# A change to a kernel

A Trainium2 kernel in Tile. Each change is traced through the code before it is run; then its result is given, and at the end why.

## The reference

~~~python
import jax, jax.numpy as jnp
from jax import lax
import numpy as np
D_MODEL = 2048
BATCH = 1
SEQ = 512
DEPTH = 1
CHUNK = 64
QBLOCK = 128
FOX_HEADS = 16
FOX_HEAD_DIM = 64
FOX_WIDTH = FOX_HEADS * FOX_HEAD_DIM
MLA_HEADS = 8
MLA_NOPE_DIM = 128
MLA_ROPE_DIM = 64
MLA_V_DIM = 128
MLA_Q_LORA = 512
MLA_KV_LORA = 256
MLA_QK_DIM = MLA_NOPE_DIM + MLA_ROPE_DIM
MLA_WIDTH = MLA_HEADS * MLA_V_DIM
ROPE_THETA = 10000.0
D_FF = 4 * D_MODEL
LN_EPS = 1e-5
RMS_EPS = 1e-6
N_ADA = 6
IN_SPLITS = (3 * FOX_WIDTH, FOX_HEADS, MLA_Q_LORA, MLA_KV_LORA, MLA_ROPE_DIM, D_MODEL, D_MODEL)
D_IN = sum(IN_SPLITS)
kernel_name = 'hybrid_fox_mla_sqrelu_block'
def layer_norm(x, g, b):
    xf = x.astype(jnp.float32)
    mu = jnp.mean(xf, axis=-1, keepdims=True)
    var = jnp.mean(jnp.square(xf - mu), axis=-1, keepdims=True)
    y = (xf - mu) * lax.rsqrt(var + LN_EPS)
    return (y * g + b).astype(x.dtype)
def rms_norm(x, g):
    xf = x.astype(jnp.float32)
    y = xf * lax.rsqrt(jnp.mean(jnp.square(xf), axis=-1, keepdims=True) + RMS_EPS)
    return (y * g).astype(x.dtype)
def rope_tables(seq_len):
    pos = jnp.arange(seq_len, dtype=jnp.float32)
    inv_freq = ROPE_THETA ** (-jnp.arange(0, MLA_ROPE_DIM, 2, dtype=jnp.float32) / MLA_ROPE_DIM)
    ang = pos[:, None] * inv_freq[None, :]
    return jnp.cos(ang), jnp.sin(ang)
def apply_rope(x, cos, sin):
    half = x.shape[-1] // 2
    x1, x2 = x[..., :half], x[..., half:]
    cos = cos.astype(x.dtype)
    sin = sin.astype(x.dtype)
    return jnp.concatenate([x1 * cos - x2 * sin, x1 * sin + x2 * cos], axis=-1)
def to_blocks(t):
    b, s = t.shape[0], t.shape[1]
    return t.reshape(b, s // QBLOCK, QBLOCK, *t.shape[2:]).swapaxes(0, 1)
def from_blocks(t):
    t = t.swapaxes(0, 1)
    return t.reshape(t.shape[0], t.shape[1] * t.shape[2], *t.shape[3:])
def fox_attention(q, k, v, log_f):
    b, s, h, dh = q.shape
    nb = s // QBLOCK
    scale = dh ** -0.5
    cum = jnp.cumsum(log_f, axis=1)
    cum_k = cum.transpose(0, 2, 1)
    k_pos = jnp.arange(s)
    def one_block(args):
        i, q_i, c_i = args
        logits = jnp.einsum('bqhd,bkhd->bhqk', q_i, k, preferred_element_type=jnp.float32) * scale
        logits = logits + (c_i.transpose(0, 2, 1)[..., :, None] - cum_k[..., None, :])
        q_pos = i * QBLOCK + jnp.arange(QBLOCK)
        mask = k_pos[None, :] <= q_pos[:, None]
        logits = jnp.where(mask, logits, -jnp.inf)
        p = jax.nn.softmax(logits, axis=-1).astype(v.dtype)
        return jnp.einsum('bhqk,bkhd->bqhd', p, v)
    out = lax.map(one_block, (jnp.arange(nb), to_blocks(q), to_blocks(cum)))
    return from_blocks(out)
def mla_attention(q_nope, q_rope, k_nope, k_rope, v):
    b, s, h, _ = q_nope.shape
    nb = s // QBLOCK
    scale = MLA_QK_DIM ** -0.5
    k_chunk = jnp.arange(s) // CHUNK
    def one_block(args):
        i, qn, qr = args
        logits = (jnp.einsum('bqhd,bkhd->bhqk', qn, k_nope, preferred_element_type=jnp.float32)
                  + jnp.einsum('bqhr,bkr->bhqk', qr, k_rope, preferred_element_type=jnp.float32)) * scale
        q_chunk = (i * QBLOCK + jnp.arange(QBLOCK)) // CHUNK
        mask = k_chunk[None, :] <= q_chunk[:, None]
        logits = jnp.where(mask, logits, -jnp.inf)
        p = jax.nn.softmax(logits, axis=-1).astype(v.dtype)
        return jnp.einsum('bhqk,bkhd->bqhd', p, v)
    out = lax.map(one_block, (jnp.arange(nb), to_blocks(q_nope), to_blocks(q_rope)))
    return from_blocks(out)
def token_mixers(u, w_in, b_forget, g_q_norm, w_q_up, g_kv_norm, w_kv_up, w_branch_fox, w_branch_mla, w_out):
    b, s, _ = u.shape
    proj = u @ w_in
    cuts = [int(v) for v in np.cumsum(IN_SPLITS)[:-1]]
    qkv, f_logit, c_q, c_kv, k_rope, g_fox, g_mla = jnp.split(proj, cuts, axis=-1)
    qkv = qkv.reshape(b, s, 3, FOX_HEADS, FOX_HEAD_DIM)
    log_f = jax.nn.log_sigmoid(f_logit.astype(jnp.float32) + b_forget.astype(jnp.float32))
    y_fox = fox_attention(qkv[:, :, 0], qkv[:, :, 1], qkv[:, :, 2], log_f).reshape(b, s, FOX_WIDTH)
    q = (rms_norm(c_q, g_q_norm) @ w_q_up).reshape(b, s, MLA_HEADS, MLA_QK_DIM)
    kv = (rms_norm(c_kv, g_kv_norm) @ w_kv_up).reshape(b, s, MLA_HEADS, MLA_NOPE_DIM + MLA_V_DIM)
    cos, sin = rope_tables(s)
    q_nope = q[..., :MLA_NOPE_DIM]
    q_rope = apply_rope(q[..., MLA_NOPE_DIM:], cos[:, None, :], sin[:, None, :])
    k_rope = apply_rope(k_rope, cos, sin)
    k_nope = kv[..., :MLA_NOPE_DIM]
    v = kv[..., MLA_NOPE_DIM:]
    y_mla = mla_attention(q_nope, q_rope, k_nope, k_rope, v).reshape(b, s, MLA_WIDTH)
    merged = jax.nn.sigmoid(g_fox) * (y_fox @ w_branch_fox) + jax.nn.sigmoid(g_mla) * (y_mla @ w_branch_mla)
    return merged @ w_out
def setup_inputs(seed: int = 0) -> dict:
    key = jax.random.key(seed)
    ks = jax.random.split(key, 24)
    beta = (8.0 * DEPTH) ** -0.25
    f32 = jnp.float32
    def nrm(k, shape, fan_in, mult=1.0):
        return jax.random.normal(k, shape, f32) * (fan_in ** -0.5) * mult
    def gain(k, shape):
        return 1.0 + 0.02 * jax.random.normal(k, shape, f32)
    def bias(k, shape):
        return 0.02 * jax.random.normal(k, shape, f32)
    return {
        'x': jax.random.normal(ks[0], (BATCH, SEQ, D_MODEL), f32),
        'c': jax.random.normal(ks[1], (BATCH, D_MODEL), f32),
        'w_ada': nrm(ks[2], (DEPTH, D_MODEL, N_ADA * D_MODEL), D_MODEL),
        'b_ada': bias(ks[3], (DEPTH, N_ADA * D_MODEL)),
        'w_in': nrm(ks[4], (DEPTH, D_MODEL, D_IN), D_MODEL),
        'b_forget': jax.random.uniform(ks[5], (DEPTH, FOX_HEADS), f32, minval=1.0, maxval=5.0),
        'g_q_norm': gain(ks[6], (DEPTH, MLA_Q_LORA)),
        'w_q_up': nrm(ks[7], (DEPTH, MLA_Q_LORA, MLA_HEADS * MLA_QK_DIM), MLA_Q_LORA),
        'g_kv_norm': gain(ks[8], (DEPTH, MLA_KV_LORA)),
        'w_kv_up': nrm(ks[9], (DEPTH, MLA_KV_LORA, MLA_HEADS * (MLA_NOPE_DIM + MLA_V_DIM)), MLA_KV_LORA),
        'w_branch_fox': nrm(ks[10], (DEPTH, FOX_WIDTH, D_MODEL), FOX_WIDTH),
        'w_branch_mla': nrm(ks[11], (DEPTH, MLA_WIDTH, D_MODEL), MLA_WIDTH),
        'w_out': nrm(ks[12], (DEPTH, D_MODEL, D_MODEL), D_MODEL, beta),
        'ln1_g': gain(ks[13], (DEPTH, D_MODEL)),
        'ln1_b': bias(ks[14], (DEPTH, D_MODEL)),
        'w_mlp_up': nrm(ks[15], (DEPTH, D_MODEL, D_FF), D_MODEL),
        'w_mlp_down': nrm(ks[16], (DEPTH, D_FF, D_MODEL), D_FF, beta),
        'ln2_g': gain(ks[17], (DEPTH, D_MODEL)),
        'ln2_b': bias(ks[18], (DEPTH, D_MODEL)),
    }
def reference(x, c, w_ada, b_ada, w_in, b_forget, g_q_norm, w_q_up, g_kv_norm, w_kv_up,
              w_branch_fox, w_branch_mla, w_out, ln1_g, ln1_b, w_mlp_up, w_mlp_down, ln2_g, ln2_b):
    alpha = (2.0 * DEPTH) ** 0.25
    for l in range(DEPTH):
        mod = jax.nn.silu(c) @ w_ada[l] + b_ada[l]
        shift1, scale1, gate1, shift2, scale2, gate2 = jnp.split(mod[:, None, :], N_ADA, axis=-1)
        u = x * (1.0 + scale1) + shift1
        mix = token_mixers(u, w_in[l], b_forget[l], g_q_norm[l], w_q_up[l], g_kv_norm[l], w_kv_up[l],
                           w_branch_fox[l], w_branch_mla[l], w_out[l])
        x = layer_norm(alpha * x + gate1 * mix, ln1_g[l], ln1_b[l])
        u2 = x * (1.0 + scale2) + shift2
        h = jnp.square(jax.nn.relu(u2 @ w_mlp_up[l])) @ w_mlp_down[l]
        x = layer_norm(alpha * x + gate2 * h, ln2_g[l], ln2_b[l])
    return x
_drawn_inputs = setup_inputs
def setup_inputs(seed=0):
    import zlib
    import numpy as np
    out = dict(_drawn_inputs(seed))
    spreads = {}
    factors = {'g_q_norm': 8.0,
     'w_q_up': 3.512,
     'g_kv_norm': 8.0,
     'ln1_g': 2.758,
     'ln1_b': 2.81,
     'ln2_g': 2.83,
     'ln2_b': 2.843}
    for name, (base, spread) in spreads.items():
        noise = np.random.default_rng([zlib.crc32(name.encode()), seed]).standard_normal(out[name].shape)
        drawn = base * np.exp(spread * noise) if base else spread * noise
        out[name] = __import__('jax').numpy.asarray(drawn.astype(out[name].dtype))
    for name, factor in factors.items():
        out[name] = (out[name] * factor).astype(out[name].dtype)
    return out
~~~

## The kernel

This version passes the check below. Parts that the changes do not touch are left out, as marked.

~~~python
import math
from contextlib import ExitStack
import numpy as np
import concourse.bass as bass
import concourse.tile as tile
from concourse import mybir
from concourse._compat import with_exitstack
F32 = mybir.dt.float32
F32R = mybir.dt.float32r
BF16 = mybir.dt.bfloat16
AF = mybir.ActivationFunctionType
ALU = mybir.AluOpType
AX = mybir.AxisListType
P = 128
S = 512
D = 2048
KT = D // P
NT = S // P
# ... lines 19 to 29 left out
RB = 3
# ... lines 31 to 36 left out
OFF_GA = 3920
# ... lines 38 to 67 left out
def f(t):
    return t.bitcast(F32)
# ... lines 70 to 95 left out
):
    nc = tc.nc
    PSUM = bass.MemoryType.PSUM
    def pool(name, bufs=1, side="left", space=None):
        st = ExitStack()
        kw = {} if space is None else {"space": space}
        if space is None:
            kw["side"] = side
        p = st.enter_context(tc.tile_pool(name=name, bufs=bufs, reuse_waits="tile", **kw))
        return p, st
    def dram(shape, name):
        return tc.dram_tile(list(shape), F32, name=name)
    gate_d = [dram([P, S], f"gate_d{i}") for i in range(2 * KT)]
    ada_d = [dram([1, 512], f"ada_d{i}") for i in range(8)]
    cum_d = dram([FH, S], "cum_d")
    cp, st_c = pool("const")
    ctx.callback(st_c.close)
    wp, st_w = pool("w")
    ctx.callback(st_w.close)
    ps, st_ps = pool("ps", space=PSUM)
    cc = cp.tile([P, 4 * P], F32, name="cc")
    nc.sync.dma_start(cc, const_f[:, 0 : 4 * P])
    ident = cc[:, 0:P]
    tri = cc[:, P : 2 * P]
    ones = cc[:, 2 * P : 3 * P]
# ... lines 121 to 126 left out
    cols = cp.tile([P, P], F32, name="cols")
    cols2 = cp.tile([P, 8], F32, name="cols2")
    g1c, b1c = cols[:, 96:112], cols[:, 112:128]
    csil = cp.tile([P, KT], F32, name="csil")
    sh2 = cp.tile([P, KT], F32, name="sh2")
    sc2 = cp.tile([P, KT], F32, name="sc2")
    ga2 = cp.tile([P, KT], F32, name="ga2")
    ba2 = cp.tile([P, KT], F32, name="ba2")
    bfb = cp.tile([P, FH], F32, name="bfb")
    b_row = b_ada[0:1, :]
    def bank(name, tag="m", bufs=2, pl=None):
        return (pl or ps).tile([P, 512], F32, name=name, tag=tag, bufs=bufs)
    def gbanks(name, pl=None):
        return [bank(f"{name}_{j}", "g", 6, pl) for j in range(4)]
    def wload(src, nk, ncol, heads=None, out=None):
        raw = wp.tile([P, 1024], F32, name="raw", tag="raw", bufs=RB)
        rv = raw[:, : nk * ncol].rearrange("p (k c) -> p k c", k=nk)
        nc.sync.dma_start(rv, src.rearrange("(k p) c -> p k c", p=P))
        whs, wls = [], []
        for k in range(nk):
            if out is None:
# ... lines 148 to 151 left out
            if heads is None:
                parts = [(rv[:, k], hi, lo)]
            else:
                nh, a, b = heads
                s4 = rv[:, k].rearrange("p (h c) -> p h c", h=nh)
                parts = []
                for o0, c0, cw in ((0, 0, a), (nh * a, a, b)):
                    d = [t[:, o0 : o0 + nh * cw].rearrange("p (h c) -> p h c", h=nh) for t in (hi, lo)]
                    parts.append((s4[:, :, c0 : c0 + cw], d[0], d[1]))
            for r_, h_, l_ in parts:
                nc.scalar.copy(h_, r_)
                nc.vector.tensor_sub(l_, r_, f(h_))
            whs.append(hi)
            wls.append(lo)
# ... lines 166 to 170 left out
    def group_fm(w, c0, ncol, acts, kts, name, done, pl=None, first=True, last=True, hold=None):
        hold = {} if hold is None else hold
        def step(i):
            if i == 0 and first:
                hold["b"] = gbanks(name, pl)
            ka, kb = kts[i], kts[i + 1]
            wh, wl = wload(w[ka * P : (kb + 1) * P, c0 : c0 + ncol], 2, ncol)
            fin = last and i + 2 == len(kts)
            todo = [(j, kk) for j in range(4) for kk in range(2)]
            if i + 2 < len(kts):
                todo.sort(key=lambda z: z[1])
            for j, kk in todo:
                ah, al = acts[(ka, kb)[kk]]
                cs = slice(j * P, (j + 1) * P)
                mm3(
                    hold["b"][j], wh[kk][:, cs], wl[kk][:, cs], ah, al,
                    first and i + kk == 0, fin and kk == 1,
                )
            if fin:
                done(hold["b"])
        return [lambda i=i: step(i) for i in range(0, len(kts), 2)]
    def group_tm(w, c0, ncol, acts, kts, name, done, pl=None, toks=range(NT), spread=1):
        hold = {}
        n = len(kts)
        def step(i):
            if i == 0:
                hold["b"] = [bank(f"{name}_{t}", "g", 6, pl) for t in toks]
                hold["w"] = []
            ka, kb = kts[i], kts[i + 1]
            hold["w"].append((i, *wload(w[ka * P : (kb + 1) * P, c0 : c0 + ncol], 2, ncol)))
            if i // 2 >= n // 2 - spread and i + 2 < n:
                return
            todo = [(b_, ic, kk) for b_ in range(len(toks)) for ic in range(len(hold["w"])) for kk in range(2)]
            if i + 2 < n:
                todo.sort(key=lambda z: z[1:])
            for b_, ic, kk in todo:
                i0, wh, wl = hold["w"][ic]
                ah, al = acts[kts[i0 + kk] - kts[0]]
                cs = slice(toks[b_] * P, (toks[b_] + 1) * P)
                mm3(
                    hold["b"][b_][:, :ncol], ah[:, cs], al[:, cs], wh[kk], wl[kk],
                    i0 + kk == 0, i0 + kk == n - 1,
                )
            hold["w"] = []
            if i + 2 == n:
                done(hold["b"])
        return [lambda i=i: step(i) for i in range(0, n, 2)]
    def merge(*lists):
        order = sorted((((i + 0.5) / len(l), n, i) for n, l in enumerate(lists) for i in range(len(l))))
        for _, n, i in order:
            lists[n][i]()
    def rstd(pl, v, n, tag):
        y = pl.tile([P, n], F32, name=f"rs_y_{tag}")
        t = pl.tile([P, n], F32, name=f"rs_t_{tag}")
        nc.scalar.activation(y, v, AF.Ln)
        nc.scalar.activation(y, y, AF.Exp, scale=-0.5)
        nc.vector.tensor_mul(t, y, y)
        nc.vector.tensor_mul(t, t, v)
        nc.vector.tensor_scalar(t, t, -0.5, 1.5, ALU.mult, ALU.add)
# ... lines 230 to 232 left out
    qT = [qk_p.tile([P, S], F32, name=f"qT{i}") for i in range(8)]
    kT = [qk_p.tile([P, S], F32, name=f"kT{i}") for i in range(8)]
    up_, st_u = pool("u", side="right")
    u = [
        (up_.tile([P, S], F32R, name=f"uh{k}"), up_.tile([P, S], F32R, name=f"ul{k}"))
        for k in range(KT)
    ]
    ap_, st_a = pool("ada", side="right")
    sp, st_s = pool("start", side="right")
    craw = sp.tile([P, KT], F32, name="craw")
    nc.sync.dma_start(craw, c.rearrange("b (p k) -> (b p) k", p=P))
    rows = sp.tile([P, P], F32, name="rows")
    nc.gpsimd.dma_start(rows[0:96, :], b_ada.rearrange("b (n p) -> (b n) p", p=P))
    nc.gpsimd.dma_start(rows[96:112, :], ln1_g.rearrange("b (n p) -> (b n) p", p=P))
    nc.gpsimd.dma_start(rows[112:128, :], ln1_b.rearrange("b (n p) -> (b n) p", p=P))
    rows2 = sp.tile([8, P], F32, name="rows2")
    nc.gpsimd.dma_start(rows2[0:4, :], g_q_norm.rearrange("b (n p) -> (b n) p", p=P))
    nc.gpsimd.dma_start(rows2[4:6, :], g_kv_norm.rearrange("b (n p) -> (b n) p", p=P))
# ... lines 251 to 281 stand in the diff
        pm = bank(n)
        for j in range(w // P):
            nc.tensor.matmul(
                pm[:, j : j + 1], acc[:, j * P : (j + 1) * P], ones[:, 0:1], start=True, stop=True
            )
        return pm
    xT = [sp.tile([P, S], F32, name=f"xT{k}") for k in range(KT)]
    xv = x[0].rearrange("(t p) f -> p t f", p=P)
    blocks = [(0, 2), (2, 4), (4, 8), (8, 12), (12, 16)]
    def x_step(kb):
        xs = sp.tile([P, NT, 2 * P], F32, name="xs", tag="xs", bufs=2)
        nc.sync.dma_start(xs, xv[:, :, kb * P : (kb + 2) * P])
        for kk in range(2):
            px = bank(f"px{kb + kk}")
            for t in range(NT):
                nc.tensor.transpose(px[:, t * P : (t + 1) * P], xs[:, t, kk * P : (kk + 1) * P], ident)
            nc.scalar.copy(xT[kb + kk], px)
    def mod_steps(bi):
        ka, kb = blocks[bi]
        w = (kb - ka) * P
# ... lines 302 to 308 stand in the diff
            nc.vector.scalar_tensor_tensor(
                scb[:, :nk], pm[:, :nk], 1.0, cols[:, KT + ka : KT + kb], ALU.add, ALU.add
            )
            pm = gemv_cols(hh[0], w, f"pmh{bi}")
            shb = sp.tile([P, 4], F32, name="shb", tag="shb", bufs=2)
# ... lines 314 to 321 stand in the diff
        return steps, finish
    def qk_steps(bi):
        ka, kb = blocks[bi]
        steps = []
        for g in range(4):
            def done(banks, g=g):
                scale = -0.125 if g < 2 else 1.0
                for j, dst in enumerate((qT + kT)[4 * g : 4 * g + 4]):
                    if bi == 0:
                        nc.scalar.activation(dst, banks[j], AF.Copy, scale=scale)
                    elif j % 2 == 0:
                        tmp = sp.tile([P, S], F32, name="tmp", tag="tmp", bufs=2)
                        nc.scalar.activation(tmp, banks[j], AF.Copy, scale=scale)
                        nc.gpsimd.tensor_add(dst, dst, tmp)
                    else:
                        nc.vector.scalar_tensor_tensor(dst, banks[j], scale, dst, ALU.mult, ALU.add)
            steps += group_fm(w_in[0], g * 512, 512, u, list(range(ka, kb)), f"qk{bi}_{g}", done)
# ... lines 339 to 344 stand in the diff
            steps, fin = mod_steps(bi + 1)
            merge(qk_steps(bi), steps)
            fin()
        else:
            merge(qk_steps(bi))
    st_s.close()
    st_a.close()
    vp, st_v = pool("v")
    v = vp.tile([P, NT, FW], F32, name="v")
# ... lines 354 to 366 left out
    tp, st_t = pool("lat_tmp", side="right")
    at = [tp.tile([P, 896], F32, name=f"at{t}") for t in range(NT)]
    zf = tp.tile([P, NT, FH], F32, name="zf")
    ss = tp.tile([P, 2, NT], F32, name="ss")
    all_k = list(range(KT))
    for g, (c0, cw) in enumerate(((0, 348), (348, 346), (694, 346))):
        def v_done(banks, g=g, c0=c0, cw=cw):
            for t in range(NT):
                if g < 2:
                    nc.scalar.copy(v[:, t, c0 : c0 + cw], banks[t][:, :cw])
                else:
                    nc.scalar.copy(v[:, t, c0:FW], banks[t][:, : FW - c0])
                    nc.vector.tensor_add(zf[:, t, :], banks[t][:, FW - c0 : cw], bfb)
        merge(group_tm(w_in[0], OFF_V + c0, cw, u, all_k, f"v{g}", v_done))
    for g in range(2):
        def a_done(banks, g=g):
            for t in range(NT):
                nc.scalar.copy(at[t][:, 416 * g : 416 * (g + 1)], banks[t][:, :416])
        merge(group_tm(w_in[0], OFF_CQ + 416 * g, 416, u, all_k, f"a{g}", a_done))
# ... lines 386 to 401 left out
    pcum = bank("pcum")
    for t in range(NT):
        for j in range(t + 1):
            nc.tensor.matmul(
                pcum[:, t * FH : (t + 1) * FH], tri if j == t else ones, zf[:, j, :],
# ... lines 407 to 411 left out
    pct = bank("pct")
    for t in range(NT):
        nc.tensor.transpose(pct[0:FH, t * P : (t + 1) * P], cum[:, t, :], ident)
# ... lines 415 to 422 left out
    nc.vector.tensor_scalar(ss[:, 0, :], ss[:, 0, :], 1.0 / QL, RMS_EPS, ALU.mult, ALU.add)
    nc.vector.tensor_scalar(ss[:, 1, :], ss[:, 1, :], 1.0 / KVL, RMS_EPS, ALU.mult, ALU.add)
# ... lines 425 to 430 left out
    for k in range(6):
        pt = bank(f"lt{k}")
        for t in range(NT):
            nc.tensor.transpose(pt[:, t * P : (t + 1) * P], at[t][:, k * P : (k + 1) * P], ident)
        dh, dl = cq[k] if k < 4 else ckv[k - 4]
        gcol = cols2[:, k : k + 1]
        nc.scalar.activation(dh, pt, AF.Copy, scale=gcol)
        nc.vector.scalar_tensor_tensor(dl, pt, gcol, f(dh), ALU.mult, ALU.subtract)
    def apply_rope(pl, src, pr, name):
        nc.tensor.matmul(pr, rotm, src, start=True, stop=True)
        t = pl.tile([P, S], F32, name=f"{name}_t", tag="db", bufs=2)
        nc.vector.tensor_mul(t, pr, sinT)
        nc.vector.tensor_mul(src, src, cosT)
        nc.vector.tensor_add(src, src, t)
    pkr = bank("pkr")
    for t in range(NT):
        nc.tensor.transpose(pkr[:, t * P : (t + 1) * P], at[t][:, 768:896], ident)
    kr = tp.tile([P, S], F32, name="kr")
    nc.scalar.copy(kr, pkr)
    apply_rope(tp, kr, bank("pkr2"), "kr")
    nc.scalar.copy(krh, kr)
    nc.vector.tensor_sub(krl, kr, f(krh))
# ... lines 453 to 491 stand in the diff
    st_a.close()
    st_g.close()
    st_u.close()
# ... lines 495 to 514 stand in the diff
        tr = bank(f"{name}_tr", tag="tr", bufs=2, pl=psa)
        for j in range(i + 1):
            nc.tensor.transpose(tr[:, j * P : (j + 1) * P], pt[:, j * P : (j + 1) * P], ident)
        for j0 in range(0, i + 1, 2):
            if j0 == i:
                sv = tr[:, j0 * P : (j0 + 1) * P]
                dh, dl = (t[slot][:, PT_OFF[j0] : PT_OFF[j0] + P] for t in (PTH, PTL))
            else:
                b0, step = ((i - 1) * P, 3 * P) if j0 == 0 else (PT_OFF[2], 2 * P)
                sv = tr[:, j0 * P : (j0 + 2) * P].rearrange("p (j q) -> p j q", j=2)
# ... lines 525 to 528 left out
            nc.scalar.copy(dh, sv)
            nc.vector.tensor_sub(dl, sv, f(dh))
    def pv(vh, vl, slot, name):
        o = bank(f"{name}_pv", tag="pv", bufs=1, pl=psa)
        for j in range(NT):
            c0 = min(j, 2) * P
            pc_ = slice(PT_OFF[j], PT_OFF[j] + S - c0)
            mm3(o[:, c0:S], vh[:, j, :], vl[:, j, :], PTH[slot][:, pc_], PTL[slot][:, pc_], j == 0, j == NT - 1)
        return o
    def fox_prep(pr):
        kh = fp.tile([P, S], F32R, name=f"kh{pr}", tag="kh", bufs=2)
        kl = fp.tile([P, S], F32R, name=f"kl{pr}", tag="kl", bufs=2)
        nc.scalar.copy(kh, kT[pr])
        nc.vector.tensor_sub(kl, kT[pr], f(kh))
        vh = fp.tile([P, NT, P], F32R, name=f"vh{pr}", tag="vh", bufs=2)
        vl = fp.tile([P, NT, P], F32R, name=f"vl{pr}", tag="vl", bufs=2)
        vs = v[:, :, pr * P : (pr + 1) * P]
        nc.scalar.copy(vh, vs)
        nc.gpsimd.tensor_sub(vl, vs, f(vh))
        return kh, kl, vh, vl
    fox_state = {}
    def fox_units(h):
        pr, par = divmod(h, 2)
        rows_ = slice(RD * par, RD * (par + 1))
        qh, ql = qz[par]
        def prep():
            if par == 0:
                fox_state[pr] = fox_prep(pr)
            nc.scalar.copy(qh[rows_, :], qT[pr][rows_, :])
            nc.vector.tensor_sub(ql[rows_, :], qT[pr][rows_, :], f(qh[rows_, :]))
            ck = fp.tile([P, S], F32, name=f"ck{h}", tag="ck", bufs=2)
            nc.sync.dma_start(ck, cum_d[h : h + 1, :].broadcast_to([P, S]))
            fox_state["ck", h] = ck
        def scores(i):
            kh, kl, _, _ = fox_state[pr]
# ... lines 564 to 566 left out
            nm = f"f{h}_{i}"
            db = fp.tile([P, S], F32, name=f"{nm}_db", tag="db", bufs=2)
            nc.gpsimd.tensor_add(db[:, :n], ck[:, :n], ncum[:, i, h : h + 1].broadcast_to([P, n]))
            sc = bank(f"{nm}_sc", tag="sc", bufs=2, pl=psa)
            qs = slice(i * P, (i + 1) * P)
            mm3(sc[:, :nn], qh[:, qs], ql[:, qs], kh[:, :nn], kl[:, :nn], True, False)
            nc.tensor.matmul(sc[:, qs], identb, mask_fox, start=False, stop=True)
            pt = fp.tile([P, S], F32, name=f"{nm}_p", tag="p", bufs=PB)
            mx = fp.tile([P, 1], F32, name=f"{nm}_mx", tag="mx", bufs=6)
            nc.vector.tensor_tensor_reduce(
                pt[:, :n], sc[:, :n], db[:, :n], 1.0, HUGE, ALU.add, ALU.min, accum_out=mx
            )
            return pt, mx, pt[:, :n]
        def tail(slot):
            _, _, vh, vl = fox_state[pr]
# ... lines 582 to 590 stand in the diff
            for j in range(3):
                for kk in range(2):
                    ah, al = cq[k0 + kk]
# ... lines 594 to 604 stand in the diff
        for j in range(2):
            rows_ = slice(RD * j, RD * (j + 1))
# ... lines 607 to 625 stand in the diff
                ov = o[:, (t - t0) * 256 : (t - t0 + 1) * 256]
                for kk in range(2):
                    ts_ = slice(t * P, (t + 1) * P)
                    mm3(
                        ov, ckv[kk][0][:, ts_], ckv[kk][1][:, ts_], wh[kk][:, 256:512], wl[kk][:, 256:512],
                        kk == 0, kk == 1,
                    )
            dh = vmh[:, t0 : t0 + 2].rearrange("p t h c -> p (t h c)")
# ... lines 634 to 646 stand in the diff
            sc = bank(f"{nm}_sc", tag="sc", bufs=2, pl=psa)
            qs = slice(i * P, (i + 1) * P)
            mm3(sc[:, :nn], qn[j][0][:, qs], qn[j][1][:, qs], kn[j][0][:, :nn], kn[j][1][:, :nn], True, False)
            mm3(sc[:, :nn], qrz[j][0][:, qs], qrz[j][1][:, qs], krh[:, :nn], krl[:, :nn], False, False)
            nc.tensor.matmul(sc[:, qs], identb, mask_mla, start=False, stop=True)
            pt = fp.tile([P, S], F32, name=f"{nm}_p", tag="p", bufs=PB)
            mx = fp.tile([P, 1], F32, name=f"{nm}_mx", tag="mx", bufs=6)
# ... lines 654 to 669 stand in the diff
        nonlocal step_no
        step_no += 1
        while pend and (pend[0][0] <= step_no or force):
            pend.pop(0)[1]()
    def later(lag, fn):
        pend.append((step_no + lag, fn))
        pend.sort(key=lambda z: z[0])
    nh = 0
    for kind, n_ in order:
        if kind == "up":
# ... lines 680 to 685 left out
        for i in range(NT):
            advance()
            pt, mx, src = scores(i)
            n = (i + 1) * P
            rsum = fp.tile([P, 1], F32, name=f"{hn}_{i}_rs", tag="rsum", bufs=6)
            nc.scalar.activation(pt[:, :n], src, AF.Exp, bias=mx, scale=-1.0, accum_out=rsum)
            def norm(pt=pt, rsum=rsum, n=n, nm=f"{hn}_{i}"):
                rinv = fp.tile([P, 1], F32, name=f"{nm}_ri", tag="rinv", bufs=6)
                nc.vector.reciprocal(rinv, rsum)
                nc.vector.tensor_scalar_mul(pt[:, :n], pt[:, :n], rinv)
            later(LAG[0], norm)
            later(LAG[1], lambda pt=pt, i=i, slot=slot, nm=f"{hn}_{i}": p_transpose(pt, i, slot, nm))
        later(LAG[2], lambda tail=tail, slot=slot: tail(slot))
    advance(True)
    st_f.close()
    st_psa.close()
    ps, st_ps = pool("ps2", space=PSUM)
    ctx.callback(st_ps.close)
# ... lines 704 to 717 stand in the diff
        (mp.tile([P, S], F32R, name=f"mgh{k}"), mp.tile([P, S], F32R, name=f"mgl{k}")) for k in range(KT)
    ]
    psl["p"] = ps
# ... lines 721 to 726 stand in the diff
            for j in range(4):
                s1 = bp.tile([P, S], F32, name="s1", tag="s1", bufs=2)
                nc.gpsimd.dma_start(s1, gate_d[4 * g + j])
                m1 = bp.tile([P, S], F32, name="m1", tag="m1", bufs=5)
                nc.vector.tensor_mul(m1, banks[j], s1)
                m1s.append(m1)
        def mla_done(banks, g=g, m1s=m1s):
            for j in range(4):
                s2 = bp.tile([P, S], F32, name="s2", tag="s2", bufs=2)
                nc.gpsimd.dma_start(s2, gate_d[KT + 4 * g + j])
                m2 = bp.tile([P, S], F32, name="m2", tag="m2", bufs=2)
                nc.vector.tensor_mul(m2, banks[j], s2)
                nc.vector.tensor_add(m2, m2, m1s[j])
# ... lines 740 to 752 stand in the diff
    rp, st_r = pool("res", side="right")
    ctx.callback(st_r.close)
    res = [rp.tile([P, D], F32, name=f"res{t}") for t in range(NT)]
    st1 = [rp.tile([P, 4, 6], F32, name=f"st1_{t}") for t in range(NT)]
    for t in range(NT):
        nc.gpsimd.dma_start(res[t], x[0][t * P : (t + 1) * P, :])
    opp = {}
    opp["p"], st_o = pool("oproj", side="right")
    def o_done(banks, g, toks):
# ... lines 762 to 764 left out
        nc.sync.dma_start(g1b, ada_d[g].broadcast_to([P, 512]))
        for bk, t in zip(banks, toks):
            tm = op.tile([P, 512], F32, name="tm", tag="tm", bufs=2)
            nc.vector.tensor_mul(tm, bk, g1b)
            nc.vector.scalar_tensor_tensor(res[t][:, cs], res[t][:, cs], ALPHA, tm, ALU.mult, ALU.add)
            nc.vector.bn_stats(st1[t][:, g, :], res[t][:, cs])
    def out_steps(g, toks, spread=1):
        return group_tm(
            w_out[0], g * 512, 512, mg, all_k, f"o{g}_{toks[0]}", lambda b_: o_done(b_, g, toks), ps, toks, spread
        )
    def normalise(t):
# ... lines 776 to 780 left out
        nc.vector.tensor_scalar(res[t], res[t], mv[:, 0:1], y, ALU.subtract, ALU.mult)
    def u2_steps(half):
        hs_ = slice(half * 256, half * 256 + 256)
        def step(k):
            pt = bank(f"yt{half}_{k}", pl=ps)
            for kk in (k, k + 1):
                pk = pt[:, kk % 2 * 256 : kk % 2 * 256 + 256]
                for t in range(2):
                    nc.tensor.transpose(
                        pk[:, t * P : (t + 1) * P], res[2 * half + t][:, kk * P : (kk + 1) * P], ident
                    )
                tt = opp["p"].tile([P, 256], F32, name="tt", tag="tt", bufs=3)
                nc.vector.tensor_scalar(tt, pk, ga2[:, kk : kk + 1], ba2[:, kk : kk + 1], ALU.mult, ALU.add)
                nc.scalar.copy(u2[kk][0][:, hs_], tt)
# ... lines 795 to 812 stand in the diff
    u2 = [
        (u2p.tile([P, S], F32R, name=f"u2h{k}"), u2p.tile([P, S], F32R, name=f"u2l{k}")) for k in range(KT)
    ]
    merge(out_steps(2, (0, 1)) + out_steps(3, (0, 1)))
    merge(out_steps(2, (2, 3)) + out_steps(3, (2, 3), 2), u2_steps(0))
    merge(u2_steps(1))
    st_m.close()
    st_o.close()
    hp, st_h = pool("mlp", side="left")
    acc = [hp.tile([P, D], F32, name=f"macc{t}") for t in range(NT)]
    g2b = hp.tile([P, D], F32, name="g2b")
    for g in range(4):
        nc.gpsimd.dma_start(g2b[:, g * 512 : (g + 1) * 512], ada_d[4 + g].broadcast_to([P, 512]))
    def mlp_up(fb):
        hs = []
        def done(banks):
            for j in range(4):
# ... lines 830 to 832 left out
                hh = hp.tile([P, S], F32R, name="hh", tag="hh", bufs=6)
                hl = hp.tile([P, S], F32R, name="hl", tag="hl", bufs=6)
                nc.scalar.copy(hh, r)
                nc.vector.tensor_sub(hl, r, f(hh))
                hs.append((hh, hl))
        merge(group_fm(w_mlp_up[0], fb * 512, 512, u2, all_k, f"u{fb}", done, ps))
        return hs
    def mlp_down(fb, hs):
        for g in range(4):
            def done(banks, g=g):
                cs = slice(g * 512, (g + 1) * 512)
                for t in range(NT):
                    ac = acc[t][:, cs]
                    if fb == 0:
                        nc.vector.tensor_copy(ac, banks[t])
                    else:
                        nc.vector.tensor_add(ac, ac, banks[t])
                    if fb == NFB - 2:
                        nc.gpsimd.tensor_mul(ac, ac, g2b[:, cs])
                        nc.gpsimd.tensor_add(res[t][:, cs], res[t][:, cs], ac)
            merge(
                group_tm(
                    w_mlp_down[0], g * 512, 512, hs, [4 * fb + k for k in range(4)], f"d{fb}_{g}", done, ps
# ... lines 856 to 875 left out
    st_u2.close()
    ep, st_e = pool("end", side="right")
    lw, st_lw = pool("lastw", side="right")
    g2t = ep.tile([P, D], F32, name="g2t")
    b2t = ep.tile([P, D], F32, name="b2t")
    nc.gpsimd.dma_start(g2t, ln2_g[0:1, :].broadcast_to([P, D]))
    nc.gpsimd.dma_start(b2t, ln2_b[0:1, :].broadcast_to([P, D]))
    r0 = (NFB - 1) * 512
    wts = {}
    for g in range(4):
        for k0 in (0, 2):
            wts[g, k0] = wload(
                w_mlp_down[0][r0 + k0 * P : r0 + (k0 + 2) * P, g * 512 : (g + 1) * 512], 2, 512,
                out=None
                if g == 3
                else [[lw.tile([P, 512], F32R, name=f"lw{n}{g}_{k0}_{k}") for n in "hl"] for k in range(2)],
            )
    for t in range(NT):
        st = ep.tile([P, 4, 6], F32, name=f"st2_{t}")
        at_, rt = acc[t], res[t]
        for g in range(4):
            cs = slice(g * 512, (g + 1) * 512)
            bk = bank(f"e{t}_{g}", "g", 6, ps)
# ... lines 899 to 911 left out
        nc.vector.scalar_tensor_tensor(nm, mv[:, 0:1], -1.0, y, ALU.mult, ALU.mult)
        for g in range(4):
            cs = slice(g * 512, (g + 1) * 512)
            if t < NT - 1 or g % 2:
                nc.scalar.activation(rt[:, cs], rt[:, cs], AF.Identity, bias=nm, scale=y)
# ... lines 917 to 919 left out
            else:
                nc.vector.scalar_tensor_tensor(rt[:, cs], rt[:, cs], mv[:, 0:1], g2t[:, cs], ALU.subtract, ALU.mult)
                nc.vector.scalar_tensor_tensor(rt[:, cs], rt[:, cs], y, b2t[:, cs], ALU.mult, ALU.add)
            nc.sync.dma_start(out[0][t * P : (t + 1) * P, cs], rt[:, cs])
    st_lw.close()
    st_e.close()
    st_h.close()
_INS = [
    "x", "c", "w_ada", "b_ada", "w_in", "b_forget", "g_q_norm", "w_q_up", "g_kv_norm", "w_kv_up",
    "w_branch_fox", "w_branch_mla", "w_out", "ln1_g", "ln1_b", "w_mlp_up", "w_mlp_down", "ln2_g", "ln2_b",
]
def kernel(**inputs):
# ... lines 932 to 938 left out
    for name, a in feed:
        arrays[f"in_{name}_dram"] = a
        args.append(
            nc.dram_tensor(f"in_{name}_dram", a.shape, mybir.dt.from_np(a.dtype), kind="ExternalInput").ap()
        )
    args.append(nc.dram_tensor("out_0_dram", (1, S, D), F32, kind="ExternalOutput").ap())
# ... lines 945 to 948 left out
~~~

## The check

Each version is built for the chip and then run in the instruction-level simulator with its race detector on. The run must end, and the outputs must be finite and agree with the reference within bounds. A version can fail by a data race, a semaphore race, a deadlock, NaN or inf, wrong values, a read of memory that it has not written, or a refusal by the build. The simulator fills memory that was never written with NaN and refuses most reads of bytes that still belong to an earlier tile. Tile gives a tile its slot at its first write; tiles of one tag take their slots in the order in which the code first writes them, while other ready work may be reordered; a deadlock over slots is found when the kernel is built. The race detector takes semaphore waits and drains, with what follows from them, as order. Queue order serves between TensorE's matmuls and transposes, except in the row-tile case below; on another engine it does not order a compute instruction's write after an earlier compute instruction's read, whatever the distance. It also counts as data races, when nothing orders them, two engines on one PSUM bank and 32-partition quadrant, reads included; two matmuls from different row tiles of one tiling mode into one bank and quadrant; and two Pool instructions in which different Q7 cores both read or both write the same 16 partitions, the cores being counted from each operand's start partition. A wait on an engine's compute instruction covers its earlier compute instructions. Most reads of SBUF or PSUM bytes last written under another tensor's name are refused, padding included.

## Change 1, to the kernel above

~~~diff
--- before.py
+++ after.py
@@ -251,31 +251,28 @@
     nc.gpsimd.dma_start(bfb, b_forget[0:1, :].broadcast_to([P, FH]))
     nc.scalar.activation(csil, craw, AF.Sigmoid)
     nc.vector.tensor_mul(csil, csil, craw)
-    pc = bank("pc")
-    nc.tensor.transpose(pc[:, 0:P], rows, ident)
-    nc.tensor.transpose(pc[:, P : P + 6], rows2[0:6, :], ident[0:6, 0:6])
-    nc.vector.tensor_copy(cols, pc[:, 0:P])
-    nc.vector.tensor_copy(cols2[:, 0:6], pc[:, P : P + 6])
     w_ada_v = w_ada[0].rearrange("(p k) n -> p k n", k=KT)
     ada_pool = {"p": ap_}
     psl = {"p": None}
-    def gemv_steps(c0, w, hold):
+    def gemv_steps(cols_at, w, holds):
         def step(k0, nk):
             apl = ada_pool["p"]
-            if k0 == 0:
-                hold.append(apl.tile([P, 512], F32, name="acc", tag="acc", bufs=3))
-            acc = hold[0]
-            raw = apl.tile([P, 1024], F32, name="araw", tag="araw", bufs=4)
-            rv = raw.rearrange("p (k c) -> p k c", k=nk)
-            nc.sync.dma_start(rv, w_ada_v[:, k0 : k0 + nk, c0 : c0 + w])
+            rvs = []
+            for c0, hold in zip(cols_at, holds):
+                if k0 == 0:
+                    hold.append(apl.tile([P, 512], F32, name="acc", tag="acc", bufs=3))
+                raw = apl.tile([P, 1024], F32, name="araw", tag="araw", bufs=4 if apl is ap_ else 3)
+                rv = raw.rearrange("p (k c) -> p k c", k=nk)
+                nc.sync.dma_start(rv, w_ada_v[:, k0 : k0 + nk, c0 : c0 + w])
+                rvs.append(rv)
             for kk in range(nk):
-                k = k0 + kk
-                if k == 0:
-                    nc.vector.tensor_scalar_mul(acc[:, :w], rv[:, kk, :], csil[:, k : k + 1])
-                else:
-                    nc.vector.scalar_tensor_tensor(
-                        acc[:, :w], rv[:, kk, :], csil[:, k : k + 1], acc[:, :w], ALU.mult, ALU.add
-                    )
+                ck_ = csil[:, k0 + kk : k0 + kk + 1]
+                for rv, hold in zip(rvs, holds):
+                    ac = hold[0][:, :w]
+                    if k0 + kk == 0:
+                        nc.vector.tensor_scalar_mul(ac, rv[:, kk, :], ck_)
+                    else:
+                        nc.vector.scalar_tensor_tensor(ac, rv[:, kk, :], ck_, ac, ALU.mult, ALU.add)
         nk = 1024 // w
         return [lambda k0=k0: step(k0, nk) for k0 in range(0, KT, nk)]
     def gemv_cols(acc, w, n):
@@ -302,7 +299,7 @@
         nk = kb - ka
         hs, hh = [], []
         steps = [lambda k=k: x_step(k) for k in range(ka, kb, 2)]
-        steps += gemv_steps(D + ka * P, w, hs) + gemv_steps(ka * P, w, hh)
+        steps += gemv_steps((D + ka * P, ka * P), w, (hs, hh))
         def finish():
             pm = gemv_cols(hs[0], w, f"pms{bi}")
             scb = sp.tile([P, 4], F32, name="scb", tag="scb", bufs=2)
@@ -314,8 +311,8 @@
             nc.vector.tensor_add(shb[:, :nk], pm[:, :nk], cols[:, ka:kb])
             for kt in range(ka, kb):
                 j = kt - ka
-                nc.vector.tensor_scalar(
-                    xT[kt], xT[kt], scb[:, j : j + 1], shb[:, j : j + 1], ALU.mult, ALU.add
+                nc.scalar.activation(
+                    xT[kt], xT[kt], AF.Identity, bias=shb[:, j : j + 1], scale=scb[:, j : j + 1]
                 )
                 nc.scalar.copy(u[kt][0], xT[kt])
                 nc.vector.tensor_sub(u[kt][1], xT[kt], f(u[kt][0]))
@@ -339,6 +336,11 @@
         return steps
     steps, fin = mod_steps(0)
     merge(steps)
+    pc = bank("pc")
+    nc.tensor.transpose(pc[:, 0:P], rows, ident)
+    nc.tensor.transpose(pc[:, P : P + 6], rows2[0:6, :], ident[0:6, 0:6])
+    nc.vector.tensor_copy(cols, pc[:, 0:P])
+    nc.vector.tensor_copy(cols2[:, 0:6], pc[:, P : P + 6])
     fin()
     for bi in range(len(blocks)):
         if bi + 1 < len(blocks):
@@ -453,39 +455,41 @@
     st_t.close()
     gp, st_g = pool("gates", side="right")
     ada_pool["p"], st_a = pool("ada2", side="right")
-    def bg_ada(vi, blk):
-        hold = []
+    def bg_ada(*which):
+        holds = [[] for _ in which]
         def finish():
-            acc = hold[0]
-            n = f"bg{vi}_{blk}"
-            if vi in (1, 2):
-                pm = gemv_cols(acc, 512, n)
-                k0 = blk * 4
-                bc = cols[:, (2 + vi) * KT + k0 : (2 + vi) * KT + k0 + 4]
-                if vi == 1:
-                    nc.vector.tensor_add(sh2[:, k0 : k0 + 4], pm[:, 0:4], bc)
+            for (vi, blk), (acc,) in zip(which, holds):
+                n = f"bg{vi}_{blk}"
+                if vi in (1, 2):
+                    pm = gemv_cols(acc, 512, n)
+                    k0 = blk * 4
+                    bc = cols[:, (2 + vi) * KT + k0 : (2 + vi) * KT + k0 + 4]
+                    if vi == 1:
+                        nc.vector.tensor_add(sh2[:, k0 : k0 + 4], pm[:, 0:4], bc)
+                    else:
+                        nc.vector.scalar_tensor_tensor(
+                            sc2[:, k0 : k0 + 4], pm[:, 0:4], 1.0, bc, ALU.add, ALU.add
+                        )
                 else:
-                    nc.vector.scalar_tensor_tensor(
-                        sc2[:, k0 : k0 + 4], pm[:, 0:4], 1.0, bc, ALU.add, ALU.add
-                    )
-            else:
-                pm = bank(n, pl=psl["p"])
-                nc.tensor.matmul(pm[0:1, :], ones[:, 0:1], acc, start=True, stop=True)
-                br = ada_pool["p"].tile([1, 512], F32, name="br", tag="br", bufs=1)
-                nc.sync.dma_start(br, b_row[:, (2 + vi) * D + blk * 512 : (2 + vi) * D + (blk + 1) * 512])
-                nc.vector.tensor_add(br, br, pm[0:1, :])
-                nc.gpsimd.dma_start(ada_d[(vi // 3) * 4 + blk], br)
-        return gemv_steps((2 + vi) * D + blk * 512, 512, hold), finish
-    bg = [(vi, blk) for vi in (1, 2) for blk in range(4)]
+                    pm = bank(n, pl=psl["p"] or ps)
+                    nc.tensor.matmul(pm[0:1, :], ones[:, 0:1], acc, start=True, stop=True)
+                    br = ada_pool["p"].tile([1, 512], F32, name="br", tag="br", bufs=1)
+                    nc.sync.dma_start(br, b_row[:, (2 + vi) * D + blk * 512 : (2 + vi) * D + (blk + 1) * 512])
+                    nc.vector.tensor_add(br, br, pm[0:1, :])
+                    nc.gpsimd.dma_start(ada_d[(vi // 3) * 4 + blk], br)
+        return gemv_steps([(2 + vi) * D + blk * 512 for vi, blk in which], 512, holds) + [finish]
+    gate_steps, bg_steps = [], []
     for g in range(8):
         def g_done(banks, g=g):
             for j in range(4):
                 sg = gp.tile([P, S], F32, name="sg", tag="sg", bufs=3)
                 nc.scalar.activation(sg, banks[j], AF.Sigmoid)
                 nc.gpsimd.dma_start(gate_d[4 * g + j], sg)
-        steps, fin = bg_ada(*bg.pop(0))
-        merge(group_fm(w_in[0], OFF_GA + 512 * g, 512, u, all_k, f"g{g}", g_done), steps)
-        fin()
+        gate_steps += group_fm(w_in[0], OFF_GA + 512 * g, 512, u, all_k, f"g{g}", g_done, ps)
+    for vi in (1, 2, 0):
+        for blk in (0, 2):
+            bg_steps += bg_ada((vi, blk), (vi, blk + 1))
+    merge(gate_steps, bg_steps)
     nc.vector.tensor_mul(ga2, g1c, sc2)
     nc.vector.tensor_mul(ba2, b1c, sc2)
     nc.vector.tensor_add(ba2, ba2, sh2)
@@ -495,20 +499,22 @@
     st_ps.close()
     psa, st_psa = pool("psa", space=PSUM)
     fp, st_f = pool("att", side="right")
+    def hilo(shape, name):
+        return tuple(fp.tile(shape, F32R, name=f"{name}{n}") for n in "hl")
+    qn = [hilo([P, S], f"qn{j}") for j in range(2)]
+    kn = [hilo([P, S], f"kn{j}") for j in range(2)]
+    vmh, vml = hilo([P, NT, 2, P], "vm")
+    qrz = [hilo([P, S], f"qr{j}") for j in range(2)]
     PT_OFF = (0, 512, 896, 1152)
     PTH = [fp.tile([P, 1408], F32R, name=f"pth{i}") for i in range(2)]
     PTL = [fp.tile([P, 1408], F32R, name=f"ptl{i}") for i in range(2)]
     for i in range(2):
         nc.gpsimd.memset(f(PTH[i][:, 1152:1280]), 0.0)
         nc.gpsimd.memset(f(PTL[i][:, 1152:1280]), 0.0)
-    qz = []
-    qrz = []
+    qz = [hilo([P, S], f"qz{j}") for j in range(2)]
     for par in range(2):
-        lst = [fp.tile([P, S], F32R, name=f"{n}{par}") for n in ("qzh", "qzl", "qrh", "qrl")]
-        for t in lst:
+        for t in qrz[par] + qz[par]:
             nc.gpsimd.memset(f(t[RD * (1 - par) : RD * (2 - par), :]), 0.0)
-        qz.append((lst[0], lst[1]))
-        qrz.append((lst[2], lst[3]))
     PB = 4
     LAG = (1, 2, 5)
     def p_transpose(pt, i, slot, name):
@@ -582,9 +588,7 @@
             o = pv(vh, vl, slot, f"f{h}")
             nc.scalar.copy(qT[pr][rows_, :], o[rows_, :])
         return prep, scores, tail, f"f{h}"
-    mla_state = {}
     def mla_up(m):
-        qn = []
         upb = [bank(f"qu{m}_{j}", tag="up", bufs=3, pl=psa) for j in range(3)]
         for k0 in (0, 2):
             wh, wl = wload(w_q_up[0][k0 * P : (k0 + 2) * P, m * 384 : (m + 1) * 384], 2, 384, (2, P, RD))
@@ -594,11 +598,9 @@
                     cs = slice(j * P, (j + 1) * P)
                     mm3(upb[j], wh[kk][:, cs], wl[kk][:, cs], ah, al, k0 + kk == 0, k0 + kk == 3)
         for j in range(2):
-            qh = fp.tile([P, S], F32R, name=f"qnh{m}_{j}", tag=f"qnh{j}", bufs=1)
-            ql = fp.tile([P, S], F32R, name=f"qnl{m}_{j}", tag=f"qnl{j}", bufs=1)
+            qh, ql = qn[j]
             nc.scalar.activation(qh, upb[j], AF.Copy, scale=-MLA_SCALE)
             nc.vector.scalar_tensor_tensor(ql, upb[j], -MLA_SCALE, f(qh), ALU.mult, ALU.subtract)
-            qn.append((qh, ql))
         qr = fp.tile([P, S], F32, name=f"qr{m}", tag="db", bufs=2)
         nc.scalar.activation(qr, upb[2], AF.Copy, scale=-MLA_SCALE)
         apply_rope(fp, qr, bank(f"qrr{m}", tag="up", bufs=3, pl=psa), f"qr{m}")
@@ -607,19 +609,14 @@
             nc.scalar.copy(qrz[j][0][rows_, :], qr[rows_, :])
             nc.vector.tensor_sub(qrz[j][1][rows_, :], qr[rows_, :], f(qrz[j][0][rows_, :]))
         wh, wl = wload(w_kv_up[0][:, m * 512 : (m + 1) * 512], 2, 512, (2, P, P))
-        kn = []
         for j in range(2):
             o = bank(f"ku{m}_{j}", tag="up", bufs=3, pl=psa)
             for kk in range(2):
                 cs = slice(j * P, (j + 1) * P)
                 mm3(o, wh[kk][:, cs], wl[kk][:, cs], ckv[kk][0], ckv[kk][1], kk == 0, kk == 1)
-            kh = fp.tile([P, S], F32R, name=f"knh{m}_{j}", tag=f"knh{j}", bufs=1)
-            kl = fp.tile([P, S], F32R, name=f"knl{m}_{j}", tag=f"knl{j}", bufs=1)
+            kh, kl = kn[j]
             nc.scalar.copy(kh, o)
             nc.vector.tensor_sub(kl, o, f(kh))
-            kn.append((kh, kl))
-        vmh = fp.tile([P, NT, 2, P], F32R, name=f"vmh{m}", tag="vmh", bufs=1)
-        vml = fp.tile([P, NT, 2, P], F32R, name=f"vml{m}", tag="vml", bufs=1)
         for t0 in range(0, NT, 2):
             o = bank(f"vu{m}_{t0}", tag="up", bufs=3, pl=psa)
             for t in (t0, t0 + 1):
@@ -634,13 +631,11 @@
             dl = vml[:, t0 : t0 + 2].rearrange("p t h c -> p (t h c)")
             nc.scalar.copy(dh, o)
             nc.vector.tensor_sub(dl, o, f(dh))
-        mla_state[m] = (qn, kn, vmh, vml)
     def mla_units(h):
         m, j = divmod(h, 2)
         def prep():
             pass
         def scores(i):
-            qn, kn, _, _ = mla_state[m]
             n = (i + 1) * P
             nn = max(n, 256)
             nm = f"m{h}_{i}"
@@ -654,16 +649,14 @@
             nc.vector.tensor_reduce(mx, sc[:, :n], axis=AX.X, op=ALU.min)
             return pt, mx, sc[:, :n]
         def tail(slot):
-            _, _, vmh, vml = mla_state[m]
             o = pv(vmh[:, :, j, :], vml[:, :, j, :], slot, f"m{h}")
             nc.scalar.copy(kT[h], o)
         return prep, scores, tail, f"m{h}"
-    order = []
-    for m in range(4):
-        order += [("up", m)] if m == 0 else []
-        order += [("f", 4 * m), ("m", 2 * m), ("f", 4 * m + 1), ("f", 4 * m + 2), ("m", 2 * m + 1)]
-        order += [("up", m + 1)] if m < 3 else []
-        order += [("f", 4 * m + 3)]
+    order = [("up", 0)]
+    for m in range(3):
+        order += [("f", 4 * m), ("m", 2 * m), ("f", 4 * m + 1), ("m", 2 * m + 1), ("f", 4 * m + 2), ("f", 4 * m + 3)]
+        order += [("up", m + 1)]
+    order += [("f", 12), ("m", 6), ("f", 13), ("m", 7), ("f", 14), ("f", 15)]
     pend = []
     step_no = 0
     def advance(force=False):
@@ -704,14 +697,15 @@
     st_l.close()
     st_v.close()
     yp, st_y = pool("y", side="right")
-    yf, ym = [], []
-    for lst, src, n in ((yf, qT, "yf"), (ym, kT, "ym")):
-        for k in range(8):
-            h_ = yp.tile([P, S], F32R, name=f"{n}h{k}")
-            l_ = yp.tile([P, S], F32R, name=f"{n}l{k}")
-            nc.scalar.copy(h_, src[k])
-            nc.vector.tensor_sub(l_, src[k], f(h_))
-            lst.append((h_, l_))
+    def y_tiles(n):
+        return [tuple(yp.tile([P, S], F32R, name=f"{n}{c_}{k}") for c_ in "hl") for k in range(8)]
+    def y_split(dst, src):
+        nc.scalar.copy(dst[0], src)
+        nc.vector.tensor_sub(dst[1], src, f(dst[0]))
+    yf, ym = y_tiles("yf"), y_tiles("ym")
+    for k in range(8):
+        y_split(yf[k], qT[k])
+    y_steps = [lambda k=k: y_split(ym[k], kT[k]) for k in range(8)]
     st_qk.close()
     mp, st_m = pool("merged")
     mg = [
@@ -721,6 +715,7 @@
     bp, st_b = pool("branch", side="right")
     ada_pool["p"], st_a = pool("ada3", side="right")
     k8 = list(range(8))
+    branch_steps = []
     for g in range(4):
         m1s = []
         def fox_done(banks, g=g, m1s=m1s):
@@ -740,13 +735,10 @@
                 mh, ml = mg[4 * g + j]
                 nc.scalar.copy(mh, m2)
                 nc.vector.tensor_sub(ml, m2, f(mh))
-        steps, fin = bg_ada(0, g)
-        merge(
-            group_fm(w_branch_fox[0], g * 512, 512, yf, k8, f"ba{g}", fox_done, ps)
-            + group_fm(w_branch_mla[0], g * 512, 512, ym, k8, f"bb{g}", mla_done, ps),
-            steps,
-        )
-        fin()
+        branch_steps += group_fm(w_branch_fox[0], g * 512, 512, yf, k8, f"ba{g}", fox_done, ps)
+        branch_steps += group_fm(w_branch_mla[0], g * 512, 512, ym, k8, f"bb{g}", mla_done, ps)
+    merge(y_steps, branch_steps[:4])
+    merge(branch_steps[4:], bg_ada((3, 0), (3, 1)) + bg_ada((3, 2), (3, 3)))
     st_a.close()
     st_b.close()
     st_y.close()
@@ -795,18 +787,7 @@
                 nc.vector.tensor_sub(u2[kk][1][:, hs_], tt, f(u2[kk][0][:, hs_]))
         steps = [lambda t=t: normalise(t) for t in (2 * half, 2 * half + 1)]
         return steps + [lambda k=k: step(k) for k in range(0, KT, 2)]
-    ada_pool["p"], st_a = pool("ada4", side="right")
-    for g in range(2):
-        fins = []
-        bgs = []
-        for blk in (2 * g, 2 * g + 1):
-            st_, fin = bg_ada(3, blk)
-            bgs += st_
-            fins.append(fin)
-        merge(out_steps(g, (0, 1, 2, 3)), bgs)
-        for fin in fins:
-            fin()
-    st_a.close()
+    merge(out_steps(0, (0, 1, 2, 3)) + out_steps(1, (0, 1, 2, 3)))
     st_o.close()
     u2p, st_u2 = pool("u2", side="right")
     opp["p"], st_o = pool("oproj2", side="right")
~~~

### Trace

1. Hunks in order.
 - `pc` and its two transposes leave the start.
 - `gemv_steps` takes two columns at once, with `acc` bufs 3 and `araw` bufs 4 in `ap_` and 3 elsewhere.
 - `mod_steps` uses one paired gemv.
 - The `xT` scale-and-shift moves from VectorE to `nc.scalar.activation`.
 - `pc` returns between `merge(steps)` and `fin()`.
 - `bg_ada` takes pairs and returns its finish as the last step; gates become one merge, with vi 0 added.
 - The att pool gets fixed `qn`, `kn`, `vmh/vml`, `qrz`, `qz` in place of tagged tiles.
 - `mla_state` goes, and `order` changes.
 - The `ym` splits become `y_steps`, run after `st_qk.close()`.
 - The branch loop becomes one list, with vi 3 beside it; pool `ada4` disappears.

2. Moved `pc`. Does anything read `cols` or `cols2` before the new place? The gemv steps read `csil`, which comes from `craw`, and `x_step` reads only `xs` and `ident`. The first reader of `cols` is `scalar_tensor_tensor(scb..., cols[:, KT + ka : KT + kb]...)` in `finish`, which `fin()` emits after `tensor_copy(cols, pc[:, 0:P])`. `cols2` is read at `gcol`, far later. The bank has tag `m`, 2 slots, and nothing emitted later has to run before its two copies. Closed.

3. Paired gemv indices. For block 0, w = 256 and nk = 4: `raw` of 1024 floats becomes [P,4,256], with k0 = 0, 4, 8, 12. For block 2, w = 512, nk = 2, and k0 runs 0, 2, ..., 14. At k0 = 0 each hold receives one `acc`; kk = 0 initialises with `tensor_scalar_mul`, and later trips add. The last trip, k0 = 14 and kk = 1, uses `csil[:, 15:16]`. Holds are (hs, hh) for columns (D + ka*P, ka*P), so scale is in hs and shift in hh, as `finish` expects.

4. Slots of the gemv. A pair takes two of three `acc` slots. The next pair takes the third and then the first, after a finish emitted earlier has read it. With `araw` at three slots, trip 0 takes 0 and 1; trip 1 takes 2 and then 0, which waits on trip 0's products. Those products need only trip 0's own two loads, so no cycle arises.

5. The ScalarE affine: `activation(xT[kt], xT[kt], AF.Identity, bias=shb[...], scale=scb[...])`. ACTIVATE computes func(scale * in + bias) with [P,1] pointers in SBUF; both operands are fp32 columns, and their full partition range is written by VectorE just above. The following `nc.scalar.copy(u[kt][0], xT[kt])` is a dependent read on the same engine, tracked by tile. Value and order match the reference's x*(1+scale)+shift.

6. `bg_ada`. `for (vi, blk), (acc,) in zip(which, holds)` unpacks one-element lists, filled at k0 = 0 of the same call. Each call has 8 + 1 steps; six calls give 54, beside 64 gate steps, and `merge` keeps each list's order. vi 1 and 2 fill `sh2` and `sc2` in fours: blk 0 covers 0:4, blk 3 covers 12:16, all before `tensor_mul(ga2, g1c, sc2)`. vi 0 writes `ada_d[0..3]`, read in `o_done`; vi 3 writes `ada_d[4..7]`, read into `g2b`. `psl["p"] or ps` gives the first PSUM pool, which closes only after this merge.

7. Space there. `ada2` gains `br`, 2 KiB, and loses one `araw`, 4 KiB. `ada3` loses 4 KiB. PSUM tags `g` 6 and `m` 2 stay at eight banks. The att tiles keep their sizes: 8 KiB for qn, 8 for kn, 8 for vm, 16 for qz and qrz. No growth.

8. Fixed `vmh/vml` are overwritten by `mla_up(m + 1)`. Can the delayed tail of head 2m+1 be emitted after that write, and so read the next group's v? Let that head's last scores be at step s. Its tail is queued with lag 5, for s+5. Then f(4m+2) advances s+1 to s+4, and the first `advance()` of f(4m+3) is s+5, which pops the tail. `("up", m + 1)` follows that head. For m = 2: m5, f10, f11 (tail of m5 popped at its first step), up 3. So the old reads precede the new writes in program order, and the write-after-read is tracked. Outside `mla_up`, `qn`, `kn` and `qrz` are read only in `scores`, which runs undelayed. Lines 680 to 685 are left out; the printed loop suffices for the lag count.

9. MLA tails write `kT[h]`, which `fox_prep(h)` reads at fox head 2h. Does the new order write first? Head m1 now precedes f2. Its tail is due at the first step of f3, after f2's scores, which need `fox_state[1]` from f2's prep. Middle: m3, f6 with `fox_prep(3)`, tail at f7. Last: m7, f14 with `fox_prep(7)`, tail at f15. Even heads follow f(4m), whose prep read `kT[2m]`. The order holds in every group.

10. Other att state. The `kh` and `vh` tags have 2 slots: pair 2 starts at f4, while pair 0's last reader, f1's tail, is emitted at f2's start. Pair 3 at f6 needs pair 1 free; f3's tail falls at m2's first step, well before. `qrz[par] + qz[par]` joins tuples; memsets zero one half, and `prep` or `mla_up` writes the other before any scores. All 16 fox and 8 MLA heads appear once.

11. `y_steps` read `kT[k]` after `st_qk.close()`, while `mg` has been declared in the pool opened next, which probably reuses that memory. Could `mg` land on `kT` before the split? An `mg` tile gets its slot at its first write, `nc.scalar.copy(mh, m2)` in `mla_done`. For g = 0 that needs the banks of `bb0`, whose matmuls take both halves of all eight `ym` pairs. Each pair comes from `y_split(ym[k], kT[k])`, whose copy and subtract both read `kT[k]`. So every `kT` read lies upstream of the first `mg` write through semaphore-ordered data.

12. Does the release of `kT` count those late reads? Releases are made per tile from all its accessors, after tracing, so these reads are included; `mg` waiting for them closes no cycle, as the reads depend on nothing in `mg`. Should the release instead stand at the close, step 11 still orders the bytes. Whether the builder objects to a tile named after its pool closed is not shown, and the Trainium skill does not say. Other new tiles, `s1`, `m1` and `ada3`, sit on the right side and must coexist with the whole merged pool.

13. Branch list. `branch_steps[:4]` is fox g = 0 (eight k in pairs), merged with eight splits; step 4 onward begins with `bb0`, so all `ym` are emitted before use. `m1` has 5 slots: four live, the next group's fox products coming after the present `mla_done`. `yf` is split before. The remaining vi 3 work finishes before `st_a.close()`.

14. Weighing. Slots, indices, values and the attention order all close. The riskiest access is the read of `kT` in `y_split` after the pool closes; it is closed by `mla_done` needing `ym`, with a builder check on closed pools as the residual doubt. The forecast is that the version passes; a build refusal is the next likeliest.

Verdict before the run: it passes the check (chance of passing: 72 in 100).

### Result

The version passed the check.

## Why change 1 passed

A near version gave wrong values:

~~~text
output 0 (1, 512, 2048): relative error 7.277e-01 (under 2e-2 is asked for); farthest at (0, 141, 1596): 18.926992416381836 for -2.0335729122161865
~~~

From that version to this one:

~~~diff
--- before.py
+++ after.py
@@ -655,6 +655,6 @@
     order = [("up", 0)]
     for m in range(3):
-        order += [("f", 4 * m), ("m", 2 * m), ("f", 4 * m + 1), ("f", 4 * m + 2), ("m", 2 * m + 1)]
-        order += [("up", m + 1), ("f", 4 * m + 3)]
+        order += [("f", 4 * m), ("m", 2 * m), ("f", 4 * m + 1), ("m", 2 * m + 1), ("f", 4 * m + 2), ("f", 4 * m + 3)]
+        order += [("up", m + 1)]
     order += [("f", 12), ("m", 6), ("f", 13), ("m", 7), ("f", 14), ("f", 15)]
     pend = []
~~~

The change gives all four MLA groups one fixed `vmh, vml` in place of a new tile per group, so program order alone decides which group's values a head's `pv` reads. The tail is delayed: `later(LAG[2], ...)` with `LAG = (1, 2, 5)`. If an MLA head's last scores are at step s, its tail is emitted at the advance numbered s+5.

Here `("m", 2 * m + 1), ("f", 4 * m + 2), ("f", 4 * m + 3)` puts two fox heads, eight advances, before `("up", m + 1)`. The tail comes out at the first advance of f(4m+3), ahead of the overwrite.

The near version put `up` directly after m(2m+1). `mla_up(m + 1)` then rewrote `vmh, vml` about five steps before the tail read them, so heads 1, 3 and 5 multiplied their probabilities by the next group's v. Tile orders this faithfully as a read after the new write, so the values are finite and wrong: relative error 7.277e-01. The message names no head, but only the order differs.

The kernel before had `up` equally early, yet `mla_state[m]` held that group's own tile, and a tag with `bufs=1` made the next tile wait for its release. The deciding rule, that a dependency follows the code's order on one tile, is from the Tile description and the code.

On a chip. No chip run of this version is shown, and a pass in the simulator leaves that open.

The trace in hindsight. Step 8 decided it: it counted the lag from m(2m+1)'s last scores, s, to s+5, the first advance of f(4m+3), before `("up", m + 1)`. That is the hazard the near version met. One detail is false, without bearing on the verdict: step 1 counts `qrz` and `qz` among the tagged tiles, but the removed lines made them once, without a `tag`, so they were fixed before. Step 8 leaned on the printed loop while the lines at the start of each `order` entry are left out. Steps 11 and 12 guessed that the merged pool reuses `kT`'s memory, and left open whether the builder objects to tiles named after `st_qk.close()`; the pass settles that doubt for this build.

To carry over. When per-iteration tiles become one fixed tile, list every delayed reader and count its lag in steps against the next writer's place in program order, since Tile no longer keeps the old contents apart.
